# A change to a kernel

A Trainium2 kernel in Tile. Each change is traced through the code before it is run; then its result is given, and at the end why.

## The inputs

From the reference program:

~~~python
D_MODEL = 1024
BATCH = 1
SEQ = 1024
DEPTH = 2
CHUNK = 64
N_EVEN = (DEPTH + 1) // 2
N_ODD = DEPTH // 2
NORM_EPS = 1e-6
RW_WIDTH = D_MODEL // 2
RW_HEAD = 64
RW_HEADS = RW_WIDTH // RW_HEAD
RW_DECAY_LORA = 64
RW_AAA_LORA = 64
RW_GATE_LORA = 128
RW_COLS = 3 * RW_WIDTH + RW_DECAY_LORA + RW_AAA_LORA + RW_GATE_LORA
RW_LN_EPS = 64e-5
MB_WIDTH = D_MODEL // 2
MB_HEAD = 64
MB_HEADS = MB_WIDTH // MB_HEAD
MB_GROUPS = 2
MB_STATE = 128
MB_CONV = 4
MB_CONV_CH = MB_WIDTH + 2 * MB_GROUPS * MB_STATE
MB_COLS = MB_WIDTH + MB_CONV_CH + MB_HEADS
MB_NORM_EPS = 1e-5
EVEN_COLS = RW_COLS + MB_COLS
EVEN_OUT = RW_WIDTH + MB_WIDTH
ML_HEADS = 8
ML_V_WIDTH = D_MODEL
ML_QK_WIDTH = D_MODEL // 2
ML_DV = ML_V_WIDTH // ML_HEADS
ML_DQK = ML_QK_WIDTH // ML_HEADS
ML_GATE_CAP = 15.0
ODD_COLS = 2 * ML_QK_WIDTH + 2 * ML_V_WIDTH + 2 * ML_HEADS
N_MEM = 256
XA_HEADS = 4
XA_HEAD = D_MODEL // XA_HEADS
D_FF = 4 * D_MODEL
kernel_name = 'hybrid_rwkv7_mamba2_mlstm_trunk'
~~~

The reference program's inputs, by name, type and shape:

~~~text
x: float32 [1, 1024, 1024]
mem: float32 [1, 256, 1024]
norm_mix_pre: float32 [2, 1024]
norm_mix_post: float32 [2, 1024]
norm_xa_pre: float32 [2, 1024]
norm_xa_post: float32 [2, 1024]
norm_mem: float32 [2, 1024]
norm_ff_pre: float32 [2, 1024]
norm_ff_post: float32 [2, 1024]
xa_wq: float32 [2, 1024, 1024]
xa_wk: float32 [2, 1024, 1024]
xa_wv: float32 [2, 1024, 1024]
xa_wo: float32 [2, 1024, 1024]
ff_up: float32 [2, 1024, 4096]
ff_down: float32 [2, 4096, 1024]
ev_w_in: float32 [1, 1024, 3336]
ev_w_out: float32 [1, 1024, 1024]
rw_mu: float32 [1, 1792]
rw_w0: float32 [1, 512]
rw_w2: float32 [1, 64, 512]
rw_a0: float32 [1, 512]
rw_a2: float32 [1, 64, 512]
rw_g2: float32 [1, 128, 512]
rw_k_k: float32 [1, 512]
rw_k_a: float32 [1, 512]
rw_r_k: float32 [1, 8, 64]
rw_ln_w: float32 [1, 512]
rw_ln_b: float32 [1, 512]
mb_conv_w: float32 [1, 4, 1024]
mb_conv_b: float32 [1, 1024]
mb_dt_bias: float32 [1, 8]
mb_A_log: float32 [1, 8]
mb_D: float32 [1, 8]
mb_norm_w: float32 [1, 512]
ml_w_in: float32 [1, 1024, 3088]
ml_w_out: float32 [1, 1024, 1024]
ml_b_gates: float32 [1, 16]
ml_norm_w: float32 [1, 1024]
~~~

## The kernel

This version passes the check below. Parts that the changes do not touch are left out, as marked.

~~~python
import math
from contextlib import ExitStack
import numpy as np
import concourse.bass as bass
import concourse.tile as tile
from concourse import mybir
from concourse._compat import with_exitstack
F32 = mybir.dt.float32
F32R = mybir.dt.float32r
AF = mybir.ActivationFunctionType
ALU = mybir.AluOpType
P = 128
T = 1024
D = 1024
NT = T // P
NK = D // P
CH = 64
NCH = T // CH
NORM_EPS = 1e-6
RW_LN_EPS = 64e-5
# ... lines 21 to 28 stand in the diff
    c = np.zeros((P, C_N), np.float32)
    p = np.arange(P)
    s = p % CH
    t = np.arange(CH)
    c[:, C_ID:C_ID + P] = np.eye(P)
# ... lines 34 to 45 stand in the diff
class Trunk:
    def __init__(self, ctx, tc, A):
        self.ctx, self.tc, self.nc, self.A = ctx, tc, tc.nc, A
        nc = self.nc
        self.uid = 0
        self.pt = 0.0
        self.lag = 1.0
        self.wx, self.raw_n = None, 0
        q = "GSSSA"
        self.st0, self.st1, self.ld1, self.ld2, self.ldw = [{"S": nc.sync, "G": nc.gpsimd, "A": nc.scalar}[c].dma_start for c in q]
        self.streams = []
        self.cp = self.pool(ctx, "const")
        self.sm = self.pool(ctx, "small", 4)
        self.ed = self.pool(ctx, "edge", 2)
        self.wr = self.pool(ctx, "wr", 2)
        self.pd = ctx.enter_context(tc.tile_pool(name="pd", bufs=2, space=bass.MemoryType.PSUM))
        self.pm = ctx.enter_context(tc.tile_pool(name="pm", bufs=2, space=bass.MemoryType.PSUM))
        self.ps_n, self.ps_apart = 0, False
        self.dram = ctx.enter_context(tc.tile_pool(name="scratch", bufs=1, space=bass.MemoryType.DRAM))
        self.ct = self.cp.tile([P, C_N], F32, name="ct")
        nc.sync.dma_start(self.ct[:], A["consts"])
        self.pc = self.cp.tile([P, Q_N], F32, name="pc")
        nc.sync.dma_start(self.pc[:], A["pcols"])
        self.nh = self.cp.tile([P, 8], F32, name="nh")
        nc.gpsimd.memset(self.nh[:], -0.5)
        self.ident = self.ct[:, C_ID:C_ID + P]
        self.bones = self.ct[:, C_ONE:C_ONE + P]
    def n(self, s):
        self.uid += 1
        return f"{s}_{self.uid}"
    def pool(self, ctx, name, bufs=1, side=None):
        return ctx.enter_context(self.tc.tile_pool(name=self.n(name), bufs=bufs, reuse_waits="tile", side=side))
    def scratch(self, shape, dt=F32):
        nm = self.n("scr")
        return self.dram.tile(shape, dt, name=nm, tag=nm)
    def xtp(self, pool):
        return [pool.tile([P, NK, T], F32R, name=self.n(s), tag=s) for s in ("xth", "xtl")]
# ... lines 83 to 87 left out
    def psm(self, chain=False):
        self.ps_n += 1
        tag = "pk" if (chain if self.ps_apart else self.ps_n % 2) else "pm"
        return self.pm.tile([P, 512], F32, name=self.n("pm"), tag=tag)
    def bg(self, gen, lat=0.0, first=False, ahead=0):
        s = [self.pt + lat, gen, self.pt, ahead]
        if first:
            self.streams.insert(0, s)
        else:
            self.streams.append(s)
    def _ready(self, s):
        r = s[0]() if callable(s[0]) else s[0]
        return None if r is None else max(r, s[2])
    def _step(self, s):
        try:
# ... lines 103 to 107 left out
            s[0] = y if callable(y) else self.pt + y * self.lag
            s[2] = self.pt
        except StopIteration:
            self.streams.remove(s)
    def tick(self):
        again = True
        while again:
            again = False
            for s in self.streams:
                r = self._ready(s)
                if r is not None and r <= self.pt:
# ... lines 119 to 121 left out
    def until(self, cond):
        while not cond():
            best = None
            for s in self.streams:
                r = self._ready(s)
                if r is not None and (best is None or r < best[0]):
                    best = (r, s)
            assert best is not None, "streams wait for each other"
            self.pt = max(self.pt, best[0])
# ... lines 131 to 133 left out
    def mm(self, out, lhsT, rhs, start=True, stop=True):
        n = 1
        for _, c in rhs.ap[1:]:
            n *= c
        if lhsT.dtype == F32R:
            self.pt += max(0.1225, n / 2400 + 0.003)
        else:
            self.pt += max(0.1, 4 * n / 2400 + 0.02)
        self.nc.tensor.matmul(out, lhsT=lhsT, rhs=rhs, start=start, stop=stop)
    def tr(self, out, in_, ident=None):
        self.pt += 0.1225
        self.nc.tensor.transpose(out, in_, self.ident if ident is None else ident)
    def mm3(self, out, a, b, start, stop):
        self.mm(out, a[0], b[0], start, False)
        self.mm(out, a[0], b[1], False, False)
        self.mm(out, a[1], b[0], False, stop)
# ... lines 150 to 153 left out
    def weights(self, src, scale=None, zero=None, into=None, raw=None):
        nc = self.nc
        self.raw_n += 1
        pool = self.wx if self.wx is not None and self.raw_n % 3 == 0 else self.wr
        if raw is None:
            raw = pool.tile([P, 1024], F32, name=self.n("wr"), tag="wr")
        if zero is not None:
# ... lines 161 to 164 left out
        if into is None:
# ... lines 166 to 169 left out
        if scale is None:
            self.split(w[0], w[1], raw[:])
        else:
            nc.scalar.activation(w[0], raw[:], AF.Copy, scale=scale)
            nc.vector.scalar_tensor_tensor(w[1], raw[:], scale, w[0].bitcast(F32), ALU.mult, ALU.subtract)
        return w
    def wstream(self, specs, ahead=1):
        got = []
        def load(i):
            while len(got) <= min(i, len(specs) - 1):
                s = specs[len(got)]
                got.append(self.weights(**s) if isinstance(s, dict) else self.weights(s))
        def get(i):
            load(i + ahead)
# ... lines 184 to 193 left out
        ps = self.psd()
# ... lines 195 to 205 left out
    def rstd(self, ss, n, eps, cols=1):
        nc = self.nc
        r1 = self.sm.tile([P, cols], F32, name=self.n("r1"), tag=f"r1{cols}")
        nc.gpsimd.tensor_scalar(r1[:], ss, 1.0 / n, eps, ALU.mult, ALU.add)
        r2 = self.sm.tile([P, cols], F32, name=self.n("r2"), tag=f"r2{cols}")
        nc.gpsimd.tensor_tensor(r2[:], r1[:], self.nh[:, :cols], ALU.pow)
        return r2
    def rms(self, src, junk, n=1024):
        ss = self.sm.tile([P, 1], F32, name=self.n("ss"), tag="ss")
        self.nc.scalar.activation(junk, src, AF.Square, accum_out=ss[:])
        return self.rstd(ss[:], n, NORM_EPS)
    def gain(self, row):
        g = self.ed.tile([P, D], F32, name=self.n("gain"), tag="gain", bufs=2)
        self.nc.sync.dma_start(g[:], row_bcast(row, D))
        return g
    def transpose_split(self, x, hi, lo):
        for h in range(2):
            ps = self.psm()
            for j in range(4):
                self.tr(ps[:, 128 * j:128 * j + 128], x[:, 512 * h + 128 * j:512 * h + 128 * j + 128])
            v = ps[:].rearrange("p (k t) -> p k t", t=128)
            self.split(hi[:, 4 * h:4 * h + 4, :], lo[:, 4 * h:4 * h + 4, :], v)
    def prenorm(self, x, gain, xn=None):
        if xn is None:
            xn = self.ed.tile([P, D], F32, name=self.n("xn"), tag="xn")[:]
        r = self.rms(x[:], xn)
        self.nc.vector.scalar_tensor_tensor(xn, x[:], r[:], gain[:], ALU.mult, ALU.mult)
        return xn
    def postnorm(self, ps, xsrc, xdst, gain, y=None):
        nc = self.nc
        xo = self.ed.tile([P, D], F32, name=self.n("xo"), tag="xo")
        nc.sync.dma_start(xo[:], xsrc)
        if y is None:
            y = self.ed.tile([P, D], F32, name=self.n("y"), tag="xn")[:]
        r = self.rms(ps, y)
        nc.vector.scalar_tensor_tensor(y, ps, r[:], gain[:], ALU.mult, ALU.mult)
        nc.vector.tensor_tensor(xo[:], xo[:], y, ALU.add)
        self.st0(xdst, xo[:])
        return xo
    def load_norm(self, src, gain, tiles, cond, free, done):
        yield cond
        x = self.ed.tile([P, D], F32, name=self.n("x"), tag="xo")
        self.nc.sync.dma_start(x[:], src)
        xn = self.prenorm(x, gain)
# ... lines 250 to 252 left out
        self.transpose_split(xn, hi, lo)
        done[0] += 1
    def tail_norm(self, xo, gain, hi, lo, done, lat=5.0, xn=None):
        xn = self.prenorm(xo, gain, xn)
        yield lat
        self.transpose_split(xn, hi, lo)
        done[0] += 1
    def memside(self, l, KP, VP, p1, p2, wx, ahead):
        nc, A = self.nc, self.A
        both = l == 0
# ... lines 263 to 285 left out
        for mt in range(2):
            self.bg(turn_mem(mt))
        self.tick()
        specs = []
        for w in ("xa_wk", "xa_wv", "xa_wqT", "xa_wo") if both else ("xa_wk", "xa_wqT", "xa_wv", "xa_wo"):
            for k in range(NK):
                d = dict(src=A[w][l, 128 * k:128 * k + 128, :])
                if w in ("xa_wk", "xa_wv"):
                    d["scale"] = gm[:, k:k + 1]
                specs.append(d)
        ws = self.wstream(specs, ahead)
        self.until(lambda: done[0] == 2)
        def kv_of(i, w0):
# ... lines 299 to 307 left out
            for mt in range(2):
                kv = p2.tile([P, D], F32, name=self.n("kv"), tag="kv")
                sc = rs[mt][:, i:i + 1]
                if mt:
                    nc.scalar.activation(kv[:], ps[mt][:], AF.Copy, scale=sc)
# ... lines 313 to 315 left out
                self.bg(turn(kv, th[:, :, sl], tl[:, :, sl]), 3.0 + mt)
            ths.append((th, tl))
        def fold(i, w0):
            th, tl = ths[i]
            self.until(lambda: cnt[1] >= 2 * i + 2)
            for h in range(4):
                w = [ws(w0 + 2 * h), ws(w0 + 1 + 2 * h)]
                for mt in range(2):
# ... lines 324 to 342 left out
                    nc.scalar.copy(o[:], ps[:])
# ... lines 344 to 348 left out
        for n_, (f, i) in enumerate(steps):
            f(i, NK * n_)
        self.wx = None
    def mix_tile(self, ps, col, out):
        nc = self.nc
        nc.scalar.activation(out, ps[:], AF.Copy, scale=self.omu[:, col:col + 1])
        nc.vector.scalar_tensor_tensor(out[:, 1:], ps[:, :T - 1], self.pc[:, Q_MU + col:Q_MU + col + 1], out[:, 1:], ALU.mult, ALU.add)
    def newton(self, x, y, u, eng=None):
# ... lines 357 to 359 left out
        nc.vector.tensor_scalar(u, u, -0.5, 1.5, ALU.mult, ALU.add)
        nc.vector.tensor_tensor(y, y, u, ALU.mult)
    def rw_pair(self, p, km, rm, vm, lora, wa, rm64, pool, pt, S):
        nc, pc = self.nc, self.pc
        mul, add = ALU.mult, ALU.add
        col = lambda q: pc[:, q + p:q + p + 1]
        nt = lambda s: self.ed.tile([P, T], F32, name=self.n(s), tag=s)
# ... lines 367 to 369 left out
        sg, a, sq = nt("xo"), nt("gain"), nt("xn")
        for rows, dst, q in ((slice(0, 64), sg, Q_W0), (slice(64, 128), a, Q_A0)):
            for sl in H:
                ps = self.psm()
                self.mm(ps[:], wa[rows, 128 * p:128 * p + 128], lora[rows, sl])
                nc.scalar.activation(dst[:, sl], ps[:], AF.Sigmoid, bias=col(q))
        nc.scalar.activation(sq[:], km[:], AF.Square, scale=col(Q_KK))
        L = nt("xo")
        v3 = lambda x: x.rearrange("p (c t) -> p c t", t=CH)
        nc.vector.tensor_tensor_scan(L[:], rm64[:], sg[:], 0.0, mul, add)
        rkw = self.sm.tile([P, P], F32, name=self.n("rkw"), tag="rkw", bufs=1)
        nc.gpsimd.tensor_scalar(rkw[:], self.bones, col(Q_RK), None, mul)
        yield 2.0
        for sl in H:
            ps = self.psm()
            self.mm(ps[:], self.bones, sq[:, sl])
            nc.vector.tensor_scalar(sq[:, sl], ps[:], 1e-24, None, ALU.max)
        y = nt("xn")
        u = pt.tile([P, T], F32, name=self.n("u"), tag="tmp")
        nc.scalar.activation(y[:], sq[:], AF.Ln)
        nc.scalar.activation(y[:], y[:], AF.Exp, scale=-0.5)
        ar = pool.tile([P, 2, T], F32, name=self.n("ar"), tag="ar")
        eP = ar[:, 1, :]
        nc.scalar.activation(eP, L[:], AF.Exp, scale=-CDEC)
        eN = nt("gain")
        nc.scalar.activation(eN[:], L[:], AF.Exp, scale=CDEC)
        self.newton(sq[:], y[:], u[:])
        yield 4.0
        kn = nt("xo")
        nc.vector.scalar_tensor_tensor(kn[:], km[:], col(Q_KK), y[:], mul, mul)
        bt = nt("xn")
        nc.vector.tensor_tensor(bt[:], kn[:], a[:], mul)
        nc.vector.tensor_tensor(bt[:], bt[:], eN[:], mul)
        yield 3.5
        nc.vector.scalar_tensor_tensor(v3(ar[:, 0, :])[:, :, 1:], v3(kn[:])[:, :, 1:], -1.0, v3(eP)[:, :, 0:CH - 1], mul, mul)
        nc.gpsimd.tensor_scalar(v3(ar[:, 0, :])[:, :, 0], v3(kn[:])[:, :, 0], -1.0, None, mul)
        nc.gpsimd.tensor_copy(self.PC[:, p, :], v3(eP)[:, :, CH - 1])
        nc.gpsimd.tensor_tensor(eP, rm[:], eP, mul)
        k2 = nt("xn")
        nc.scalar.activation(k2[:], a[:], AF.Identity, scale=col(Q_KA), bias=self.oka[:, p:p + 1])
        nc.vector.tensor_tensor(k2[:], k2[:], km[:], mul)
        yield 3.5
        kt = nt("xo")
        nc.vector.tensor_tensor(kt[:], k2[:], eN[:], mul)
        nc.gpsimd.tensor_tensor(k2[:], k2[:], rm[:], mul)
        self.km_free[0] += 1
# ... lines 416 to 423 stand in the diff
                rows = slice(CH * j, CH * j + CH)
                for x in range(2):
                    self.ld1(s[rows, :, x ^ j, :], D4[p, rows, 2 * i + x, :].rearrange("p (c t) -> p c t", t=CH))
        yield 10.0
        bv = nt("xn")
        for sl in H:
            ps = self.psm()
            self.mm(ps[:], rkw[:], k2[:, sl])
            nc.vector.tensor_tensor(bv[:, sl], ps[:], vm[:, sl], mul)
        self.vm_free[0] += 1
        self.st1(S["BV"][:, :, p, :].rearrange("w p t -> p w t"), bv[:].rearrange("p (w t) -> p w t", t=P))
        muv = self.ct[:, C_MU:C_MU + P].unsqueeze(1).broadcast_to([P, 4, P])
        for g in range(4):
            cg = slice(4 * g, 4 * g + 4)
            yield 2.5
            pss = [self.psm() for _ in range(2)]
            for c in range(4):
                for j in range(2):
                    s = slice(CH * j, CH * j + CH)
                    cc = 4 * g + c
                    self.mm(pss[j][:, P * c:P * c + P], st[0][s, cc].rearrange("p a t -> p (a t)"), ar[s, :, CH * cc:CH * cc + CH])
            AB = pt.tile([P, 2, 4, P], F32, name=self.n("AB"), tag="tmp")
            for j in range(2):
                nc.vector.tensor_tensor(AB[:, j], pss[j][:].rearrange("p (c t) -> p c t", t=P), muv, mul)
                self.st1(S["ABK"][cg, :, p, j, :].rearrange("c p t -> p c t"), AB[:, j])
            for i, s in enumerate(st):
                ps = self.psm()
                for c in range(4):
                    self.tr(ps[:, P * c:P * c + P], s[:, 4 * g + c].rearrange("p a t -> p (a t)"))
                tm = pool.tile([P, 4, P], F32, name=self.n("tm"), tag=f"tm{i}")
                nc.scalar.copy(tm[:].rearrange("p c t -> p (c t)"), ps[:])
                self.st1(S["TM"][i, cg, :, p, :].rearrange("c p t -> p c t"), tm[:])
        self.rw_done[0] += 1
    def rw_inverse(self, q, pool, pt, S):
# ... lines 458 to 460 left out
        block = lambda s: self.ed.tile([P, B, B], F32, name=self.n(s), tag="xo") if q else pool.tile([P, B, B], F32, name=self.n(s), tag=s)
# ... lines 462 to 473 left out
        for i in range(1, B):
            if i < 8 and i % 4 == 1 or i >= 8:
                pr = pt.tile([P, B, B], F32, name=self.n("pr"), tag="tmp")
            pv = pr[:, :i, :i]
            nc.vector.tensor_tensor(pv, Ts[:, :i, :i].rearrange("p k j -> p j k"), As[:, :i, i].unsqueeze(1).broadcast_to([P, i, i]), ALU.mult)
            nc.vector.tensor_reduce(Ts[:, i, :i], pv, mybir.AxisListType.X, ALU.add)
# ... lines 480 to 482 left out
        for n_, x in enumerate((Ts, As)):
            for a in range(2):
                for j in range(2):
                    r0 = 64 * a + 32 * j
                    for b in range(2):
                        dst = S["T"][n_, :, CH * j + B * b:CH * j + B * b + B, 2 * q + a, B * b:B * b + B]
                        (nc.scalar if b else nc.sync).dma_start(dst, x[r0 + 16 * b:r0 + 16 * b + 16])
        self.inv_done[0] += 1
        self.inv_t = self.pt + 5.0
    def rw_chunk(self, c, S, pool, sgd, g2):
        nc, ct = self.nc, self.ct
        mul, add = ALU.mult, ALU.add
        w, x = divmod(c, 2)
        cs = slice(CH * x, CH * x + CH)
        NB = 2
# ... lines 498 to 509 stand in the diff
        self.ld2(BK[:].rearrange("p a j t -> p a (j t)"), S["TM"][0, c])
# ... lines 511 to 517 stand in the diff
        ps = self.psm()
        pv = q4(ps[:, :256])
        ps2 = self.psm()
        pv2 = q4(ps2[:, :256])
        for a, j, s, o in heads:
            self.mm(pv[s, a], AB[s, a, j, 0:CH], Tn[s, a])
# ... lines 524 to 530 stand in the diff
        ps = self.psm()
# ... lines 532 to 561 stand in the diff
            pv = q4(ps[:, :256])
            for a, j, s, o in heads:
                self.mm(pv[s, a], BK[:, a, j], UV[:, a, j])
            S1 = pool.tile([P, 4, CH], F32, name=self.n("S"), tag="S")
            pcb = self.PC[:, :, c].unsqueeze(2).broadcast_to([P, 4, CH])
            if S0 is None:
                nc.vector.tensor_tensor(S1[:], pv, pcb, mul)
            else:
                nc.vector.tensor_tensor(S1[:], pv, S0[:], add)
                nc.vector.tensor_tensor(S1[:], S1[:], pcb, mul)
            self.S0, self.S_c, self.S_t = S1, c + 1, self.pt + 1.2
# ... lines 573 to 615 stand in the diff
        nc.vector.tensor_tensor(yc, yc, ps[:], mul)
        self.st1(S["Y"][w, 0], yc)
        self.rp_done[0] += 1
    def yts(self, w):
        if w not in self.yt:
            self.yt[w] = [self.yp.tile([P, NK, P], F32R, name=self.n(s), tag=s) for s in ("yth", "ytl")]
            self.yt_n[w] = 0
        return self.yt[w]
    def yt_part(self, w):
        self.yt_n[w] += 1
        self.yt_t[w] = self.pt + 1.5
    def mb_conv(self, i, ps, pool, S):
        nc, pc = self.nc, self.pc
        e = pool.tile([P, T], F32, name=self.n("ce"), tag="cv")
        col = lambda k: pc[:, Q_CW + 4 * i + k:Q_CW + 4 * i + k + 1]
        nc.scalar.activation(e[:], ps[:], AF.Identity, scale=col(3), bias=pc[:, Q_CB + i:Q_CB + i + 1])
        for d in (1, 2, 3):
            nc.vector.scalar_tensor_tensor(e[:, d:], ps[:, :T - d], col(3 - d), e[:, d:], ALU.mult, ALU.add)
        sg = pool.tile([P, T], F32, name=self.n("cs"), tag="cv")
        nc.scalar.activation(sg[:], e[:], AF.Sigmoid)
        nc.gpsimd.tensor_tensor(e[:], e[:], sg[:], ALU.mult)
        self.st1(S["XBC"][:, :, i, :].rearrange("w p t -> p w t"), e[:].rearrange("p (w t) -> p w t", t=P))
    def rm128(self, pool):
        r = pool.tile([8, T], F32, name=self.n("rm128"), tag="tmp")
# ... lines 640 to 642 left out
    def mb_dt(self, ps, pool, S):
        nc, pc = self.nc, self.pc
        nt = lambda s: pool.tile([8, T], F32, name=self.n(s), tag="cv")
        A8 = self.sm.tile([8, 1], F32, name=self.n("A8"), tag="A8")
        nc.scalar.activation(A8[:], pc[0:8, Q_S + 1:Q_S + 2], AF.Exp)
        nc.vector.tensor_scalar(A8[:], A8[:], -1.0, None, ALU.mult)
        x = nt("ce")
        nc.vector.tensor_scalar(x[:], ps[0:8, :], pc[0:8, Q_S:Q_S + 1], None, ALU.add)
        e = nt("cs")
        nc.vector.scalar_tensor_tensor(e[:], x[:], -1.0, x[:], ALU.mult, ALU.max)
        nc.scalar.activation(e[:], e[:], AF.Exp, scale=-1.0)
        nc.scalar.activation(e[:], e[:], AF.Ln, bias=1.0)
        nc.vector.scalar_tensor_tensor(x[:], x[:], 0.0, e[:], ALU.max, ALU.add)
        self.st1(S["AD"][1], x[:])
        nc.vector.tensor_scalar(e[:], x[:], A8[:], None, ALU.mult)
        r = self.rm128(pool)
        nc.vector.tensor_tensor_scan(x[:], r[:], e[:], 0.0, ALU.mult, ALU.add)
        self.st1(S["AD"][0], x[:])
    def mb_z(self, t, xt, ws, pool, S):
        nc = self.nc
        ts = slice(P * t, P * t + P)
        ps = self.psm()
# ... lines 665 to 671 left out
        self.st1(S["Z"][t], sg[:])
    def mb_window(self, w, S, Db, pool):
        nc, ct = self.nc, self.ct
        mul, add, sub = ALU.mult, ALU.add, ALU.subtract
        ws = slice(P * w, P * w + P)
        b64 = lambda x: x.unsqueeze(2).broadcast_to([P, 8, CH])
        h8 = lambda x: x.rearrange("p (h c) -> p h c", h=8)
        nt = lambda s: pool.tile([P, 512], F32, name=self.n(s), tag=s, bufs=1)
        yield lambda: 0.0 if self.mw_s[0] >= w else None
        xbc = pool.tile([P, 8, P], F32, name=self.n("xbc"), tag="xbc", bufs=1)
        self.ld2(xbc[:], S["XBC"][w])
        z = nt("z")
        self.ld2(z[:], S["Z"][w])
        aB = pool.tile([P, 8, P], F32, name=self.n("aB"), tag="aB", bufs=1)
        ad = S["AD"][0, :, ws]
        self.ld2(aB[:], bass.AP(ad.tensor, ad.offset, [[0, P], [T, 8], [1, P]]))
        a8 = pool.tile([8, 2, P], F32, name=self.n("a8"), tag="a8", bufs=1)
        self.ld2(a8[:], S["AD"][:, :, ws].rearrange("a h t -> h a t"))
        yield 4.5
        ps = self.psm()
        for i in range(2):
            self.tr(ps[:, 8 * i:8 * i + 8], a8[:, i, :], self.ident[0:8, 0:8])
        aT = self.sm.tile([P, 2, 8], F32, name=self.n("aT"), tag="aT")
        nc.vector.tensor_copy(aT[:].rearrange("p a h -> p (a h)"), ps[:, 0:16])
        ps = self.psm()
        for i in range(4):
            self.tr(ps[:, 128 * i:128 * i + 128], xbc[:, i, :])
        xdt, y = nt("xdt"), pool.tile([P, 512], F32, name=self.n("my"), tag="my")
        nc.vector.tensor_tensor(h8(xdt[:]), h8(ps[:]), b64(aT[:, 1, :]), mul)
        nc.vector.tensor_tensor(h8(y[:]), h8(ps[:]), b64(Db[:]), mul)
        ps = self.psm()
        for g in range(2):
            self.tr(ps[:, 128 * g:128 * g + 128], xbc[:, 4 + g, :])
        for g in range(2):
            self.mm(ps[:, 256 + 128 * g:384 + 128 * g], xbc[:, 4 + g, :], xbc[:, 6 + g, :])
        Bt = pool.tile([P, 2, P], F32, name=self.n("Bt"), tag="Bt", bufs=1)
        nc.scalar.copy(Bt[:].rearrange("p g n -> p (g n)"), ps[:, :256])
        CB = pool.tile([P, 2, P], F32, name=self.n("CB"), tag="CB", bufs=1)
        cau = ct[:, C_CAU:C_CAU + P]
        nc.vector.tensor_tensor(CB[:], ps[:, 256:].rearrange("p (g t) -> p g t", g=2), cau.unsqueeze(1).broadcast_to([P, 2, P]), mul)
        ea = self.sm.tile([P, 3, 8], F32, name=self.n("ea"), tag="ea")
        nc.scalar.activation(ea[:, 0, :], aT[:, 0, :], AF.Exp)
        nc.vector.tensor_tensor(ea[:, 1, :], aB[:, :, P - 1], aT[:, 0, :], sub)
        nc.scalar.activation(ea[:, 1, :], ea[:, 1, :], AF.Exp)
        nc.scalar.activation(ea[:, 2, :], aB[:, :, P - 1], AF.Exp)
# ... lines 717 to 719 left out
        nc.scalar.activation(G[:], G[:], AF.Exp)
        for g in range(2):
            gs = slice(4 * g, 4 * g + 4)
            nc.vector.tensor_tensor(G[:, gs, :], G[:, gs, :], CB[:, g, :].unsqueeze(1).broadcast_to([P, 4, P]), mul)
        xde = nt("xde")
        nc.gpsimd.tensor_tensor(h8(xde[:]), h8(xdt[:]), b64(ea[:, 1, :]), mul)
        yield 6.0
        M0 = self.M0
        if w < NT - 1:
            ps = self.psm()
            for g in range(2):
                c = slice(256 * g, 256 * g + 256)
                self.mm(ps[:, c], Bt[:, g, :], xde[:, c])
            M1 = pool.tile([P, 512], F32, name=self.n("M"), tag="M")
            if M0 is None:
                nc.vector.tensor_copy(M1[:], ps[:])
            else:
                nc.gpsimd.tensor_tensor(h8(M1[:]), h8(M0[:]), b64(ea[:, 2, :]), mul)
                nc.vector.tensor_tensor(M1[:], M1[:], ps[:], add)
            self.M0 = M1
        ps = self.psm()
        for h in range(8):
            c = slice(CH * h, CH * h + CH)
            self.mm(ps[:, c], G[:, h, :], xdt[:, c])
        nc.vector.tensor_tensor(y[:], y[:], ps[:], add)
        if M0 is not None:
            ps = self.psm()
            for g in range(2):
                c = slice(256 * g, 256 * g + 256)
                self.mm(ps[:, c], xbc[:, 6 + g, :], M0[:, c])
            t = nt("xde")
            nc.vector.tensor_tensor(h8(t[:]), h8(ps[:]), b64(ea[:, 0, :]), mul)
            nc.gpsimd.tensor_tensor(y[:], y[:], t[:], add)
        nc.gpsimd.tensor_tensor(y[:], y[:], z[:], mul)
        self.mw_s[0] += 1
        ss = self.sm.tile([P, 2], F32, name=self.n("ss2"), tag="ss2")
        jk = nt("xde")
        for g in range(2):
            c = slice(256 * g, 256 * g + 256)
            nc.scalar.activation(jk[:, c], y[:, c], AF.Square, accum_out=ss[:, g:g + 1])
        r = self.rstd(ss[:], 256, MB_EPS, 2)
# ... lines 761 to 764 left out
        ps = self.psm()
        for i in range(4):
            self.tr(ps[:, 128 * i:128 * i + 128], y[:, 128 * i:128 * i + 128])
        nc.scalar.copy(y[:], ps[:])
        self.st1(S["Y"][w, 1], y[:])
        self.mb_done[0] += 1
    def mix_join(self, w, S):
        yield lambda: 0.0 if self.op_done[0] >= w - 1 and self.mw_done[0] >= w and self.rp_done[0] > w and self.mb_done[0] > w else None
        y = self.wr.tile([P, NK, P], F32, name=self.n("yr"), tag="wr")
        nc = self.nc
        self.ld2(y[:].rearrange("p (a k) t -> p a (k t)", a=2), S["Y"][w].rearrange("a p t -> p a t"))
        yield 3.0
        yt = self.yts(w)
        self.split(yt[0][:], yt[1][:], y[:])
        self.yt_part(w)
        self.mw_done[0] += 1
    def outproj(self, w, wo, x_in, x_out, gain):
        ts = slice(P * w, P * w + P)
        yt = self.yt.pop(w)
        ps = self.psd()
        for h in range(2):
            sl = slice(512 * h, 512 * h + 512)
            for k in range(NK):
                self.mm3(ps[:, sl], (yt[0][:, k, :], yt[1][:, k, :]), (wo[k][0][:, sl], wo[k][1][:, sl]), k == 0, k == NK - 1)
        self.postnorm(ps[:], x_in[ts, :], x_out[ts, :], gain)
# ... lines 790 to 796 stand in the diff
        self.km_free, self.vm_free, self.mw_s = [0], [0], [0]
        self.S_c, self.S_t, self.inv_t = 0, 0.0, 0.0
        self.rw_done, self.inv_done, self.ck_done, self.mw_done, self.mb_done = [0], [0], [0], [0], [0]
        self.yt, self.yt_n, self.yt_t = {}, {}, {}
        self.rp_done, self.op_done = [0], [0]
        far = ExitStack()
        self.wb = self.pool(near, "wb", 2, sides[0])
        pt = self.pool(near, "tmp", 2, sides[0])
        pq = self.pool(far, "mq", 1, sides[1])
        self.omu = pq.tile([P, 14], F32, name="omu")
        nc.vector.tensor_scalar(self.omu[:], pc[:, Q_MU:Q_MU + 14], -1.0, 1.0, ALU.mult, ALU.add)
        self.oka = pq.tile([P, 4], F32, name="oka")
        nc.vector.tensor_scalar(self.oka[:], pc[:, Q_KA:Q_KA + 4], -1.0, 1.0, ALU.mult, ALU.add)
        self.PC = pq.tile([P, 4, NCH], F32, name="PC")
        sgd = pq.tile([P, T], F32, name="sgd")
        order = [12, 13]
# ... lines 813 to 821 left out
        lora = p1.tile([P, T], F32, name="lora")
# ... lines 823 to 827 left out
        rm64 = p1.tile([P, T], F32, name="rm64")
# ... lines 829 to 832 left out
        def zeros():
            for c in range(0, NCH, 4):
                for i in range(2):
                    nc.sync.dma_start(S["T"][i, c:c + 4].rearrange("c p a t -> p c (a t)"), zt[:].unsqueeze(1).broadcast_to([P, 4, 256]))
                    yield 12.0
        self.bg(zeros(), 20.0)
        self.mix_tile(pss[0], 12, lora)
        nc.scalar.activation(lora[0:64, :], lora[0:64, :], AF.Tanh)
        self.mix_tile(pss[1], 13, sgd)
        nc.scalar.activation(sgd[:], sgd[:], AF.Sigmoid)
        for q in range(2):
            self.bg(self.rw_inverse(q, p2, pt, S))
        m = []
        def chunks():
            yield lambda: 0.0 if self.rw_done[0] == 4 and self.inv_done[0] >= 1 else None
            c1.close()
            closed[0] = 1
            self.ps_apart = True
# ... lines 851 to 856 stand in the diff
            p = self.pool(far, "w3", 2, sides[1])
            self.yp = self.pool(far, "yt", 2, sides[1])
            Db = p.tile([P, 8], F32, name="Db", bufs=1)
            nc.sync.dma_start(Db[:], row_bcast(A["mb_D"][0], 8))
            for w in range(NT):
                self.bg(self.mb_window(w, S, Db, p))
            for w in range(NT):
                self.bg(self.mix_join(w, S))
        dense, closed = [0], [0]
        self.bg(chunks())
        ws.load(2)
        for n_, i in enumerate(order[2:]):
            w = ws(2 + n_)
            ws.load(3 + n_)
            ps = self.fm(w, xt)
            if i < 14:
                s = ("rm", "km", "vm")[i // 4]
                self.until(lambda: self.vm_free[0] >= i % 4 if s == "vm" else self.km_free[0] >= i % 4 - 1)
                t = p2.tile([P, T], F32, name=self.n(s), tag=s, bufs=1 if s == "vm" else 2)
                self.mix_tile(ps, i, t[:])
                m.append(t)
                if len(m) == 3:
                    self.bg(self.rw_pair(i % 4, m[0], m[1], m[2], lora, wa, rm64, p2, pt, S), first=True)
                    m = []
            else:
                self.mb_conv(i - 14, ps, pt, S)
        w = ws(nw)
        self.until(lambda: closed[0])
        with ExitStack() as ctx:
            pz = self.pool(ctx, "zw", 2, sides[1])
            zw = []
            for j in range(2):
                z = pz.tile([P, 2, 1024], F32R, name=self.n("zw"), tag="zw")
                zw.append(self.weights(A["ev_z"][2 + j], into=(z[:, 0, :], z[:, 1, :])))
            ps = self.fm(w, xt)
            zw = [ws(nw + 1), ws(nw + 2)] + zw
            self.mb_dt(ps, pt, S)
            for t in range(NT):
                self.mb_z(t, xt, zw, pt, S)
# ... lines 896 to 905 left out
        sc = [None if k < 4 else pc[:, Q_MBN + k - 4:Q_MBN + k - 3] for k in range(NK)]
# ... lines 907 to 910 left out
    def mix_end(self, l, near, far, sides, pw, src, scales, x_in, x_out):
        wo = self.w8(pw)
        n = [0]
        def load():
            for k in range(NK):
                self.weights(src[0, P * k:P * k + P, :], scale=scales[k], into=wo[k])
                n[0] += 1
                yield 1.2
        self.bg(load(), first=True)
# ... lines 920 to 922 left out
        for w in range(NT):
            self.until(lambda: self.yt_n.get(w) == 1)
            self.pt = max(self.pt, self.yt_t[w])
# ... lines 926 to 928 left out
    def ml_gates(self, ps, pool, S):
        nc, pc = self.nc, self.pc
        mul, add, sub = ALU.mult, ALU.add, ALU.subtract
        nt = lambda s, n=8: pool.tile([n, T], F32, name=self.n(s), tag=s, bufs=1)
        gs = nt("gs", 40)
        bg = self.sm.tile([40, 1], F32, name=self.n("bg"), tag="bg")
        nc.vector.tensor_scalar(bg[:], pc[0:40, Q_S + 2:Q_S + 3], 1.0 / GATE_CAP, None, mul)
        nc.scalar.activation(gs[:], ps[0:40, :], AF.Tanh, scale=1.0 / GATE_CAP, bias=bg[:])
        nc.vector.tensor_scalar(gs[:], gs[:], GATE_CAP, None, mul)
        e = nt("ge", 40)
        nc.vector.scalar_tensor_tensor(e[32:40], gs[32:40], -1.0, gs[32:40], mul, ALU.max)
        nc.scalar.activation(e[32:40], e[32:40], AF.Exp, scale=-1.0)
        nc.scalar.activation(e[32:40], e[32:40], AF.Ln, bias=1.0)
        nc.vector.scalar_tensor_tensor(e[32:40], gs[32:40], 0.0, e[32:40], ALU.min, sub)
        lf = nt("lf")
        nc.sync.dma_start(lf[:], e[32:40, :])
        li = gs[0:8, :]
        m = nt("gm")
        nc.vector.tensor_tensor_scan(m[:], lf[:], li, 0.0, add, ALU.max)
        rm = nt("rm")
# ... lines 949 to 951 left out
        b = nt("gb")
        nc.vector.tensor_tensor_scan(b[:], rm[:], lf[:], 0.0, mul, add)
        bm = nt("bm")
# ... lines 955 to 959 left out
        si = nt("rm")
        mp = self.sm.tile([8, 8], F32, name=self.n("mp"), tag="mp")
        nc.vector.memset(mp[:], 0.0)
        nc.vector.tensor_copy(mp[:, 1:8], w8(m[:])[:, 0:7, P - 1])
        nc.vector.tensor_tensor(w8(si[:]), w8(bm[:]), mp[:].unsqueeze(2).broadcast_to([8, 8, P]), add)
        nc.scalar.activation(si[:], si[:], AF.Exp)
        nc.sync.dma_start(S["G"][1], si[:])
        ws = nt("gb")
        nc.vector.tensor_tensor(w8(ws[:]), w8(lb[:]), w8(bm[:])[:, :, P - 1:P].broadcast_to([8, 8, P]), add)
        nc.scalar.activation(ws[:], ws[:], AF.Exp)
        nc.sync.dma_start(S["G"][3], ws[:])
        nc.scalar.activation(m[:], m[:], AF.Exp, scale=-1.0)
        nc.sync.dma_start(S["G"][4], m[:])
    def ml_window(self, w, S, pool):
        nc, ct = self.nc, self.ct
        mul, add = ALU.mult, ALU.add
# ... lines 976 to 984 left out
        nc.sync.dma_start(G[:], bass.AP(ap.tensor, ap.offset, [[0, P], [T, 8], [1, P]]))
        sib = pool.tile([P, 4, P], F32, name=self.n("sib"), tag="sib")
        for j in range(2):
            ap = S["G"][1, j:8, ws]
            nc.sync.dma_start(sib[CH * j:CH * j + CH], bass.AP(ap.tensor, ap.offset, [[0, CH], [2 * T, 4], [1, P]]))
# ... lines 990 to 993 left out
        ps = self.psm()
        for i in range(3):
            self.tr(ps[:, 8 * i:8 * i + 8], g3[:, i, :], self.ident[0:8, 0:8])
        gT = self.sm.tile([P, 3, 8], F32, name=self.n("gT"), tag="gT")
        nc.vector.tensor_copy(gT[:].rearrange("p a h -> p (a h)"), ps[:, 0:24])
        for h in range(8):
            nc.vector.tensor_scalar(G[:, h, :], G[:, h, :], gT[:, 0, h:h + 1], 1.0, add, ALU.min)
        nc.scalar.activation(G[:], G[:], AF.Exp)
        cau = ct[:, C_CAU:C_CAU + P].unsqueeze(1)
        nc.gpsimd.tensor_tensor(G[:], G[:], cau.broadcast_to([P, 8, P]), mul)
        qs = pool.tile([P, 4, P], F32, name=self.n("qs"), tag="qs", bufs=1)
        if w > 0:
            nc.vector.tensor_tensor(qs[:], qk[:, 0], sib[:], mul)
        hs = lambda h: slice(CH * (h % 2), CH * (h % 2) + CH)
        ps = self.psm()
        for a in range(4):
            self.tr(ps[:, P * a:P * a + P], qk[:, 1, a, :])
        kw = pool.tile([P, 8, CH], F32, name=self.n("kw"), tag="kw", bufs=1)
        if w < NT - 1:
            nc.vector.tensor_tensor(kw[:], ps[:].rearrange("p (h c) -> p h c", h=8), gT[:, 1, :].unsqueeze(2).broadcast_to([P, 8, CH]), mul)
        yield 5.5
        pss = [self.psm() for _ in range(2)]
        for h in range(8):
            i = h // 2
            self.mm(pss[h % 2][:, P * i:P * i + P], qk[hs(h), 1, i, :], qk[hs(h), 0, i, :])
        for g, ps in enumerate(pss):
# ... lines 1020 to 1023 left out
        if w < NT - 1:
            C1 = pool.tile([P, 4, P + 1], F32, name=self.n("C"), tag="C")
            for g0, gn in ((0, 2), (2, 2)):
                ps = self.psm()
                pv = ps[:, :gn * (P + 1)].rearrange("p (a v) -> p a v", v=P + 1)
                for i in range(gn):
                    for j in range(2):
                        h = 2 * (g0 + i) + j
                        self.mm(pv[hs(h), i, :], kw[:, h, :], v1[:, h, :])
                if C0 is None:
                    nc.vector.tensor_copy(C1[:, g0:g0 + gn, :], pv)
                else:
                    for i in range(gn):
                        a = g0 + i
                        nc.vector.scalar_tensor_tensor(C1[:, a, :], C0[:, a, :], sib[:, a, P - 1:P], pv[:, i, :], mul, add)
# ... lines 1039 to 1041 left out
        y = self.ed.tile([P, 8, P], F32, name=self.n("ly"), tag="xn")
        so = self.ed.tile([P, 8, P], F32, name=self.n("so"), tag="xo")
        nc.sync.dma_start(so[:].rearrange("p h v -> p (h v)"), S["O"][w])
        dn = self.sm.tile([P, 2, 8], F32, name=self.n("dn"), tag="dn")
        for g0, gn in ((0, 3), (1, 3), (6, 1), (7, 1)):
            ps = self.psm()
            pv = ps[:, :gn * (P + 1)].rearrange("p (h v) -> p h v", v=P + 1)
            for i in range(gn):
                h = g0 + 2 * i
                self.mm(pv[:, i, :], G[:, h, :], v1[:, h, :], True, C0 is None)
                if C0 is not None:
                    self.mm(pv[:, i, :], qs[hs(h), h // 2, :], C0[hs(h), h // 2, :], False, True)
            c = slice(g0, g0 + 2 * gn - 1, 2)
            nc.vector.tensor_scalar(dn[:, 0, c], pv[:, :, P], -1.0, None, mul)
            nc.vector.tensor_tensor(dn[:, 0, c], dn[:, 0, c], pv[:, :, P], ALU.max)
            nc.vector.tensor_tensor(dn[:, 0, c], dn[:, 0, c], gT[:, 2, c], ALU.max)
            nc.vector.reciprocal(dn[:, 1, c], dn[:, 0, c])
            nc.vector.tensor_tensor(y[:, c, :], pv[:, :, 0:P], dn[:, 1, c].unsqueeze(2).broadcast_to([P, gn, P]), mul)
        self.mw_y[0] += 1
        ss = self.sm.tile([P, 8], F32, name=self.n("ss8"), tag="ss8")
        for h in range(8):
            nc.scalar.activation(G[:, h, :], y[:, h, :], AF.Square, accum_out=ss[:, h:h + 1])
        r = self.rstd(ss[:], P, NORM_EPS, 8)
# ... lines 1065 to 1072 left out
    def mixer1(self, xt, near, sides, prev, x_in, x_out, cond, _):
        nc, A, pc = self.nc, self.A, self.pc
        S = {"QK": self.scratch([NT, P, 2, 4, P]), "V": self.scratch([NT, P, D]), "O": self.scratch([NT, P, D]), "G": self.scratch([5, 8, T])}
# ... lines 1076 to 1078 left out
        self.rp_done, self.op_done = [0], [0]
# ... lines 1080 to 1140 left out
    def xattn(self, l, near, sides, pw, xa, x_in, x_out, KP, VP):
# ... lines 1142 to 1149 left out
        def pt(t):
# ... lines 1151 to 1170 left out
        for t in range(NT):
# ... lines 1172 to 1180 left out
            sm = self.sm.tile([P, 4], F32, name=self.n("sm"), tag="sm")
            pr.append(self.wr.tile([P, 1024], F32, name=self.n("p"), tag="wr") if t < 2 else p1.tile([P, 1024], F32, name=self.n("p"), tag=f"p{t}"))
# ... lines 1183 to 1187 left out
            pv = pr[t][:].rearrange("p (h m) -> p h m", m=256)
# ... lines 1189 to 1214 left out
    def mlp(self, l, xt, qx, side, x_in, x_out, cond, l_next=None):
# ... lines 1216 to 1248 left out
        def add(ps, t, h, c):
# ... lines 1250 to 1281 left out
        for ps, (t, h) in zip(pss, th):
# ... lines 1283 to 1373 left out
~~~

## The check

Each version is built for the chip and then run in the instruction-level simulator with its race detector on. The run must end, and the outputs must be finite and agree with the reference within bounds. A version can fail by a data race, a semaphore race, a deadlock, NaN or inf, wrong values, a read of memory that it has not written, or a refusal by the build. The simulator fills memory that was never written with NaN and refuses most reads of bytes that still belong to an earlier tile. Tile gives a tile its slot at its first write; tiles of one tag take their slots in the order in which the code first writes them, while other ready work may be reordered; a deadlock over slots is found when the kernel is built.

## Change 1, to the kernel above

~~~diff
--- before.py
+++ after.py
@@ -21,8 +21,8 @@
 MB_EPS = 1e-5
 GATE_CAP = 15.0
 CDEC = math.exp(-0.5)
-C_ID, C_ONE, C_MU, C_M1, C_LEV, C_CAU, C_I64 = 0, 128, 256, 384, 448, 768, 896
-C_N = 960
+C_ID, C_ONE, C_MU, C_CAU, C_LEV = 0, 128, 256, 384, 512
+C_N = 576
 Q_MU, Q_W0, Q_A0, Q_KK, Q_KA, Q_RK, Q_LW, Q_LB, Q_CW, Q_CB, Q_MBN, Q_MLN, Q_S = 0, 14, 18, 22, 26, 30, 34, 38, 42, 74, 82, 86, 94
 Q_N = 97
 def const_table():
@@ -34,12 +34,8 @@
     c[:, C_ONE:C_ONE + P] = (p[:, None] // CH) == (p[None, :] // CH)
     c[:, C_MU:C_MU + CH] = s[:, None] < t[None, :]
     c[:, C_MU + CH:C_MU + 2 * CH] = s[:, None] <= t[None, :]
-    c[:, C_M1:C_M1 + CH] = (s[:, None] // 2 == t[None, :] // 2) & (s[:, None] < t[None, :])
-    for i, m in enumerate((2, 4, 8, 16, 32)):
-        r = (s[:, None] // (2 * m) == t[None, :] // (2 * m)) & ((s[:, None] // m) % 2 == 1) & ((t[None, :] // m) % 2 == 0)
-        c[:, C_LEV + CH * i:C_LEV + CH * (i + 1)] = r
+    c[:, C_LEV:C_LEV + CH] = ((s[:, None] // 32) % 2 == 1) & ((t[None, :] // 32) % 2 == 0)
     c[:, C_CAU:C_CAU + P] = p[:, None] <= p[None, :]
-    c[:, C_I64:C_I64 + CH] = s[:, None] == t[None, :]
     return c
 def row_bcast(ap, n, parts=P):
     return bass.AP(ap.tensor, ap.offset, [[0, parts], [1, n]])
@@ -416,8 +412,8 @@
         D4 = S["FM"]
         for i, x in enumerate((bt, kt, ar[:, 0, :], vm)):
             self.st1(D4[p, :, i, :], x[:] if i != 2 else x)
-        for x in range(2):
-            self.st1(S["AR"][:, :, p, x].rearrange("w p t -> p w t"), ar[:, x].rearrange("p (w t) -> p w t", t=P))
+        self.st1(S["AR0"][:, :, p].rearrange("c p t -> p c t"), v3(ar[:, 0]))
+        self.st1(S["AR1"][:, :, p].rearrange("w p t -> p w t"), ar[:, 1].rearrange("p (w t) -> p w t", t=P))
         st = [pool.tile([P, NCH, 2, CH], F32, name=self.n(s), tag=s) for s in ("bk", "av")]
         for i, s in enumerate(st):
             for j in range(2):
@@ -498,12 +494,16 @@
         q4 = lambda v: v.rearrange("p (a t) -> p a t", a=4)
         nt = lambda s, b=None: pool.tile([P, 4, CH], F32, name=self.n(s), tag=s, bufs=b)
         heads = [(a, j, slice(CH * j, CH * j + CH), slice(CH - CH * j, 2 * CH - CH * j)) for a in range(4) for j in range(2)]
-        yield lambda: 0.0 if self.ck_done[0] >= c + 1 - NB and self.rp_done[0] >= w - 2 else None
+        yield lambda: 0.0 if self.ck_done[0] >= c + 1 - NB and self.rp_done[0] >= w - 1 else None
         if x == 0:
-            self.ar = pool.tile([P, 4, 2, P], F32, name=self.n("car"), tag="car")
-            self.ld2(self.ar[:], S["AR"][w])
-            self.yw = pool.tile([P, 4, P], F32, name=self.n("yw"), tag="yw", bufs=3)
-        ar, yw = self.ar, self.yw
+            self.ar1 = pool.tile([P, 4, P], F32, name=self.n("car"), tag="car")
+            self.ld2(self.ar1[:], S["AR1"][w])
+            self.yw = pool.tile([P, 8, CH], F32, name=self.n("yw"), tag="yw")
+        ar1, yw = self.ar1, self.yw
+        ar0, TB = self.diag[c % 2]
+        hs = (slice(0, CH), slice(CH, P))
+        for j in range(2):
+            self.ld2(ar0[hs[j], :, j, :], S["AR0"][c, hs[j]])
         AB = pool.tile([P, 4, 2, P], F32, name=self.n("cAB"), tag="cAB")
         self.ld2(AB[:], S["ABK"][c])
         BK = pool.tile([P, 4, 2, CH], F32, name=self.n("cBK"), tag="cBK")
@@ -511,7 +511,7 @@
         UV = pool.tile([P, 4, 2, CH], F32, name=self.n("cUV"), tag="cUV")
         self.ld2(UV[:].rearrange("p a j t -> p a (j t)"), S["TM"][1, c])
         yield lambda: self.inv_t if self.inv_done[0] == 2 else None
-        Tn, TT = nt("cT"), nt("cTT")
+        Tn, TT = nt("cT", 1), nt("cTT")
         self.ld2(Tn[:], S["T"][0, c])
         self.ld2(TT[:], S["T"][1, c])
         yield 4.5
@@ -524,7 +524,7 @@
         for a, j, s, o in heads:
             self.mm(pv2[s, a], AB[o, a, j, 0:CH], UV[o, a, j])
         X = nt("cR")
-        nc.vector.tensor_tensor(X[:], pv, ct[:, C_LEV + 4 * CH:C_LEV + 5 * CH].unsqueeze(1).broadcast_to([P, 4, CH]), mul)
+        nc.vector.tensor_tensor(X[:], pv, ct[:, C_LEV:C_LEV + CH].unsqueeze(1).broadcast_to([P, 4, CH]), mul)
         akv = nt("akv")
         nc.scalar.copy(akv[:], pv2)
         yield 1.0
@@ -532,30 +532,26 @@
         pv = q4(ps[:, :256])
         for a, j, s, o in heads:
             self.mm(pv[s, a], X[s, a], TT[s, a])
-        nc.vector.tensor_tensor(TT[:], pv, TT[:], add)
+        for j in range(2):
+            nc.vector.tensor_tensor(TB[hs[j], :, j, :], pv[hs[j]], TT[hs[j]], add)
         yield lambda: self.S_t if self.S_c == c else None
         S0 = self.S0
         R = akv
+        bd = lambda t, a: t[:, a].rearrange("p j t -> p (j t)")
         if S0 is not None:
             ps = self.psm(True)
             pv = q4(ps[:, :256])
-            for a, j, s, o in heads:
-                self.mm(pv[s, a], ar[s, a, 0, cs], S0[s, a])
+            for a in range(4):
+                self.mm(pv[:, a], bd(ar0, a), S0[:, a])
             R = nt("cR")
             nc.vector.tensor_tensor(R[:], pv, akv[:], add)
             yield 0.8
         ps = self.psm(True)
         pv = q4(ps[:, :256])
-        for a, j, s, o in heads:
-            self.mm(pv[s, a], TT[s, a], R[s, a])
+        for a in range(4):
+            self.mm(pv[:, a], bd(TB, a), R[:, a])
         nc.scalar.copy(UV[0:CH, :, 0, :], pv[0:CH])
         nc.vector.tensor_copy(UV[CH:, :, 1, :], pv[CH:])
-        if S0 is not None:
-            ps2 = self.psm(True)
-            pv2 = q4(ps2[:, :256])
-            for a, j, s, o in heads:
-                self.mm(pv2[s, a], S0[s, a], ar[s, a, 1, cs])
-            nc.scalar.copy(yw[:, :, cs], pv2)
         yield 0.8
         if c < NCH - 1:
             ps = self.psm(True)
@@ -573,43 +569,39 @@
         ps = self.psm(True)
         pv = q4(ps[:, :256])
         for a, j, s, o in heads:
-            self.mm(pv[s, a], UV[:, a, j], AB[:, a, j, CH:])
-        if S0 is not None:
-            nc.vector.tensor_tensor(yw[:, :, cs], yw[:, :, cs], pv, add)
-        else:
-            nc.scalar.copy(yw[:, :, cs], pv)
+            if S0 is not None:
+                self.mm(pv[s, a], ar1[s, a, cs], S0[s, a], True, False)
+            self.mm(pv[s, a], AB[:, a, j, CH:], UV[:, a, j], S0 is None, True)
+        for j in range(2):
+            nc.scalar.copy(yw[cs, j:8:2, :], pv[hs[j]])
         self.ck_done[0] += 1
         if x == 1:
-            self.bg(self.rw_post(w, yw, S, pool, sgd, g2), 1.0, ahead=0)
-    def rw_post(self, w, yw, S, pool, sgd, g2):
+            self.bg(self.rw_post(w, yw, S, sgd, g2), 1.0)
+    def rw_post(self, w, yw, S, sgd, g2):
         nc, pc = self.nc, self.pc
         mul, add = ALU.mult, ALU.add
-        f = lambda x: x.rearrange("p a t -> p (a t)")
         yield lambda: 0.0 if self.rp_done[0] >= w else None
         t1 = self.ed.tile([P, 2, 512], F32, name=self.n("pt"), tag="xo")
-        t2 = self.ed.tile([P, 2, 512], F32, name=self.n("pt"), tag="xn")
-        yc, bv, sq, y = t1[:, 0, :], t1[:, 1, :], t2[:, 0, :], t2[:, 1, :]
+        sq = self.ed.tile([P, 8, CH], F32, name=self.n("pt"), tag="xn")
+        yc, bv = t1[:, 0, :], t1[:, 1, :]
         self.ld2(bv, S["BV"][w].rearrange("p a t -> p (a t)"))
+        b64 = lambda x: x.unsqueeze(2).broadcast_to([P, 8, CH])
+        st = self.sm.tile([P, 2, 8], F32, name=self.n("st"), tag="st")
+        nc.vector.tensor_reduce(st[:, 0], yw[:], mybir.AxisListType.X, add)
+        nc.vector.tensor_scalar(st[:, 0], st[:, 0], -1.0 / CH, None, mul)
+        nc.vector.tensor_tensor(yw[:], yw[:], b64(st[:, 0]), add)
+        nc.scalar.activation(sq[:], yw[:], AF.Square)
+        nc.vector.tensor_reduce(st[:, 1], sq[:], mybir.AxisListType.X, add)
+        r = self.rstd(st[:, 1], CH, RW_LN_EPS, 8)
+        nc.vector.tensor_tensor(yw[:], yw[:], b64(r[:]), mul)
+        yield 6.0
         ps = self.psm()
-        self.mm(ps[:], self.bones, f(yw[:]))
-        nc.vector.scalar_tensor_tensor(yc, ps[:], -1.0 / CH, f(yw[:]), mul, add)
-        nc.scalar.activation(sq, yc, AF.Square)
-        yield 2.0
-        ps = self.psm()
-        self.mm(ps[:], self.bones, sq)
-        nc.vector.tensor_scalar(sq, ps[:], 1.0 / CH, RW_LN_EPS, mul, add)
-        nc.scalar.activation(y, sq, AF.Ln)
-        nc.scalar.activation(y, y, AF.Exp, scale=-0.5)
-        nc.vector.tensor_tensor(yc, yc, y, mul)
-        nc.vector.tensor_tensor(y, y, y, mul)
-        nc.vector.tensor_tensor(y, y, sq, mul)
-        nc.vector.tensor_scalar(y, y, -0.5, 1.5, mul, add)
-        nc.vector.tensor_tensor(yc, yc, y, mul)
+        for a in range(4):
+            self.tr(ps[:, 128 * a:128 * a + 128], yw[:, 2 * a:2 * a + 2].rearrange("p h v -> p (h v)"))
         for a in range(4):
             c = slice(128 * a, 128 * a + 128)
-            nc.vector.tensor_scalar(yc[:, c], yc[:, c], pc[:, Q_LW + a:Q_LW + a + 1], pc[:, Q_LB + a:Q_LB + a + 1], mul, add)
-        nc.gpsimd.tensor_tensor(yc, yc, bv, add)
-        yield 6.0
+            nc.scalar.activation(yc[:, c], ps[:, c], AF.Identity, scale=pc[:, Q_LW + a:Q_LW + a + 1], bias=pc[:, Q_LB + a:Q_LB + a + 1])
+        nc.vector.tensor_tensor(yc, yc, bv, add)
         ps = self.psm()
         for a in range(4):
             self.mm(ps[:, 128 * a:128 * a + 128], g2[:, 128 * a:128 * a + 128], sgd[:, 128 * w:128 * w + 128])
@@ -790,7 +782,7 @@
         self.op_done[0] += 1
     def mixer0(self, xt, near, sides, prev, x_in, x_out, cond, mem):
         nc, A, pc = self.nc, self.A, self.pc
-        S = {"FM": self.scratch([4, P, 4, T]), "AR": self.scratch([NT, P, 4, 2, P]), "BV": self.scratch([NT, P, 4, P]),
+        S = {"FM": self.scratch([4, P, 4, T]), "AR0": self.scratch([NCH, P, 4, CH]), "AR1": self.scratch([NT, P, 4, P]), "BV": self.scratch([NT, P, 4, P]),
              "ABK": self.scratch([NCH, P, 4, 2, P]), "TM": self.scratch([2, NCH, P, 4, P]), "T": self.scratch([2, NCH, P, 4, CH]),
              "Y": self.scratch([NT, 2, P, 512]), "XBC": self.scratch([NT, P, 8, P]), "Z": self.scratch([NT, P, 512]), "AD": self.scratch([2, 8, T])}
         self.S0 = self.M0 = None
@@ -851,6 +843,11 @@
             p = self.pool(far, "w2", 2, sides[1])
             g2 = p.tile([P, 512], F32, name="g2", bufs=1)
             nc.sync.dma_start(g2[:], A["rw_g2"][0])
+            self.diag = []
+            for i in range(2):
+                self.diag.append([p.tile([P, 4, 2, CH], F32, name=self.n(v), tag=f"{v}{i}", bufs=1) for v in ("car0", "cTB")])
+                for v in self.diag[i]:
+                    nc.gpsimd.memset(v[:], 0.0)
             for c in range(NCH):
                 self.bg(self.rw_chunk(c, S, p, sgd, g2))
             yield lambda: 0.0 if dense[0] else None
~~~

### Trace

1. The diff, hunk by hunk.
- Constants: `C_CAU` moves to 384, `C_LEV` to 512, `C_N` is 576. `C_M1`, `C_I64` and four level masks go.
- `rw_pair`: scratch `AR` becomes `AR0` [16,128,4,64] and `AR1` [8,128,4,128].
- `rw_chunk` head: the wait becomes `rp_done >= w - 1`. `yw` is [P,8,64] with the pool's 2 slots. `ar0` and `TB` come from `self.diag[c % 2]`.
- `cT` drops to one slot.
- The mask read moves to `C_LEV`.
- The `TT` update is written into `TB`. Two chain products become block-diagonal, K=128. The `ps2` block goes.
- Output: two matmuls accumulate in `pv[s, a]` with operands swapped, then two ScalarE copies fill `yw`.
- `rw_post`: statistics along the free axis, four transposes, affine on ScalarE.
- `mixer0`: scratch shapes, and four `diag` tiles zeroed by GpSimd.

2. Constants. The ranges are ID 0..127, ONE 128..255, MU 256..383, CAU 384..511, LEV 512..575, which matches 576. The old read at `C_LEV + 4 * CH` was m=32. Its extra term `s // 64 == t // 64` is always true for s, t below 64, so the new mask is the same. Any use of `C_M1` or `C_I64` in the left-out lines is not visible.

3. Scratch. `AR0[:, :, p]` as `p c t` is [128,16,64], the shape of `v3(ar[:, 0])`. `AR1[:, :, p]` is [128,8,128] on both sides. The chunks start only at `rw_done[0] == 4`, so every p is stored before the first `ld2`. For c=0, j=1 the load is `AR0[0, 64:128]` [64,4,64] into `ar0[64:128, :, 1, :]` [64,4,64].

4. Block-diagonal tiles. `bd(ar0, a)` is [128,128], with row (j,k) and column (j',t). The blocks with j≠j' are written by `nc.gpsimd.memset(v[:], 0.0)` and by nothing later. So `pv[(j',t), v]` sums over rows of half j' only, which is the old `mm(pv[s,a], ar[s,a,0,cs], S0[s,a])`. `TB` works the same way, its diagonal blocks being `pv[hs[j]] + TT[hs[j]]`. The SBUF input and the output start on the same partition, and there is one PSUM input. Both operands of these matmuls start at partition 0, a single row tile.

5. Reuse of `diag[c % 2]`. Can chunk c+2 load `ar0` before chunk c's matmul is traced? Chunk 2 waits for `ck_done >= 2 + 1 - 2 = 1`, chunk 15 for 14. The increment `self.ck_done[0] += 1` follows all of a chunk's reads, and chunks finish in order through `S_c == c`. The overwrite is traced later and ordered as a write after read on the same tile.

6. Slots. `yw` for w=2 is allocated once `rp_done >= 1`, so `rw_post(0)` has traced its last read of window 0's slot. Two slots suffice. `cT` has one slot: chunk c loads `Tn`, yields 4.5, then reads it. Chunk c+1's load waits for those matmuls, which need `TT` of chunk c, and that load stands directly after `Tn` of chunk c on the queue. No cycle follows from the printed lines.

7. Values of the output. The old result was S0ᵀ·ar1 + UVᵀ·AB in [v,t]. The new one is `ar1[s,a,cs]`ᵀ·`S0[s,a]` + `AB[:,a,j,CH:]`ᵀ·`UV[:,a,j]` in [t,v], its transpose. `yw[cs, j:8:2, :]` puts time on partition 64x+t and head 2a+j on the middle axis. The copies move partitions, for x=0, j=1 from 64..127 to 0..63. Both starts are quadrant starts.

8. Accumulation bits. For a=0, j=0 the first matmul has start set and clears the bank's bits on quadrants 0-1, then writes columns 0..63. The second adds onto the same columns. For a=1 the start clears those bits again, but the a=0 group is already closed and its data stay. The flags are sound.

9. Row tiles in that same loop. Do two TensorE writes from different row tiles reach one bank? For c=0, `S0` is None: only `AB[:, a, j, CH:]` runs, 128 rows from partition 0, one row tile. From c=1 on each head has two matmuls.
- j=0: `ar1[0:64, a, cs]` and `S0[0:64, a]` start at partition 0, output partitions 0..63. The K=128 matmul also starts at row 0.
- j=1: `ar1[64:128, a, cs]` and `S0[64:128, a]` start at partition 64, output partitions 64..127. The next instruction, `AB[:, a, 1, CH:]`, starts at row 0 and writes the same partitions 64..127, columns 0..63 for a=0, of the same `ps`.

The Trainium skill, "TensorE: Matmul & The Clock Gate", states that the row position is the start partition of the operands, so these two sit at row 64 and row 0. The Trainium skill, "PSUM — Partial Sum Buffer", states that different row tiles cannot access one bank at the same time and that software has to synchronise them. Both instructions are on TensorE, where Tile gives queue order only.

10. A possible closure. The K=128 matmul spans rows 64..127 as well, so the two overlap in the array, and the page's measurement concerns row tiles of one tiling mode. Whether a 64-row tile followed by a full-height matmul is held apart, the Trainium skill does not say. The passing `ml_window` has the reverse pair in one bank: `G[:, h, :]` with 128 rows, then `qs[hs(h), ...]` from row 64 for odd h. Its groups `(0, 3), (1, 3), (6, 1), (7, 1)` separate odd from even heads by bank. That places the hazard between disjoint row ranges, not between a half-height and a full-height matmul.

11. Disjoint ranges are therefore checked. The sequence for a=0 is rows 0..63 into quadrants 0-1, rows 0..127 into 0-1, rows 64..127 into 2-3, rows 0..127 into 2-3, then for a=1 rows 0..63 into 0-1. In each quadrant only one half-height tile ever writes: rows 0..63 into partitions 0..63, rows 64..127 into partitions 64..127. The rule is per bank and quadrant, and no quadrant receives two disjoint row tiles. The suspicion of step 9 is reduced to a residual risk.

12. `rw_post`. `yw` is complete when x=1 ends: both partition halves, heads 0..7. The mean over v is subtracted, and the variance goes through `rstd(st[:, 1], 64, RW_LN_EPS, 8)` with `nh[:, :8]`, which is 8 wide. Each transpose takes [128,128] and yields partition (j,v) by time, the old layout for `Q_LW`, `Q_LB` and `bv`. ScalarE alone reads that bank. `yc` is written in four pieces before the add. `t1` holds an `xo` slot across `yield 6.0`, whereas `sq` has its last read before the yield.

13. Space in `w2`. It gains 4×1024 bytes of `diag` and 256 bytes of `st` in `small`. It loses 4096 on `car`, 2048 on `yw` and 1024 on `cT`, and `ct` loses 1536. The total falls.

14. Weighing. Values, shapes and space agree. The riskiest new access is the j=1 pair into one PSUM tile. `pv[s, a]` ties each half-height row tile to its own quadrants. A smaller risk is a slot cycle on `cT` or `xo` under the new stream timing. The version is forecast to pass.

Verdict before the run: it passes the check (chance of passing: 70 in 100).

### Result

The version passed the check.

## Why change 1 passed

A near version failed with a data race:

~~~text
PsumBankConflict: PSUM bank conflict (core 0): PE WRITE(pm_675_4068) and the earlier PE WRITE(pm_675_4068) both use PSUM bank 5, partitions 64-95, and nothing orders them: the earlier instruction is PE instruction #2261 and engine PE is only synchronized with PE instructions through #2252. PSUM collision: two Tensor Engine matmuls from different row tiles (stationary operands at SBUF partitions 0 and 64, tiling mode 64x64) write the same PSUM bank quadrant (partitions 64-127 and 64-127) without ordering. The PE array runs different row tiles of one tiling mode concurrently; on trn2 this is NRT error 1004 (PSUM_COLLISION) at 4 or more fp32 columns per matmul and silently wrong sums at 1-2 col [cut]
~~~

From that version to this one:

~~~diff
--- before.py
+++ after.py
@@ -568,10 +568,11 @@
             self.S0, self.S_c, self.S_t = S1, c + 1, self.pt + 1.2
         ps = self.psm(True)
-        pv = ps[cs, :].rearrange("p (a j t) -> p a j t", a=4, j=2)
+        pv = q4(ps[:, :256])
         for a, j, s, o in heads:
             if S0 is not None:
-                self.mm(pv[:, a, j], ar1[s, a, cs], S0[s, a], True, False)
-            self.mm(pv[:, a, j], AB[:, a, j, CH:], UV[:, a, j], S0 is None, True)
-        nc.scalar.copy(yw[cs].rearrange("p h v -> p (h v)"), ps[cs, :])
+                self.mm(pv[s, a], ar1[s, a, cs], S0[s, a], True, False)
+            self.mm(pv[s, a], AB[:, a, j, CH:], UV[:, a, j], S0 is None, True)
+        for j in range(2):
+            nc.scalar.copy(yw[cs, j:8:2, :], pv[hs[j]])
         self.ck_done[0] += 1
         if x == 1:
~~~

The weakest place is the output loop of `rw_chunk`, where the change adds a half-height matmul to each head's accumulation: `self.mm(pv[s, a], ar1[s, a, cs], S0[s, a], True, False)`. Its operands start at SBUF partition 0 for j=0 and 64 for j=1, two row tiles writing one PSUM tile.

The deciding rule is in the message: two matmuls from different row tiles of one tiling mode may not write the same bank quadrant unordered. The Trainium skill, "PSUM — Partial Sum Buffer", reports that collision for one bank and quadrant, while the vendor guide it quotes forbids different row tiles the same bank outright; the message is narrower than that quote.

The output `pv[s, a]` uses the same slice `s` as the operands: rows 0..63 write only partitions 0..63, rows 64..127 only 64..127. The near version took `ps[cs, :]` and wrote `pv[:, a, j]`, so both j landed on the partitions of `cs`, 64..127 for x=1. That matches "stationary operands at SBUF partitions 0 and 64" and "partitions 64-127 and 64-127". The pair is likely the `ar1` matmuls of j=0 and j=1, first met at c=1, since c=0 has `S0` None. The price is two ScalarE copies into `yw[cs, j:8:2, :]`. Behaviour on the chip: not run.

The trace in hindsight. Step 11 decided it: each half-height row tile writes only its own quadrants through `pv[s, a]`, exactly what the near version lacked. Two statements are false by the printed code, though neither changes the forecast. Step 13 counts `diag` as 4×1024 bytes: a [P, 4, 2, CH] tile in F32 takes 2048 bytes per partition, so the four take 8192 and `w2` itself grows by 1024; with `st` and `ct` counted, the total still falls, by 256. Step 6 says that the matmuls reading `Tn` need `TT`: they read only `AB` and `Tn`. The pass settles, for the checker only, step 10's doubt about a 64-row matmul followed by a full-height one onto the same partitions, step 2's unseen uses of `C_M1` and `C_I64`, and the slot cycles on `cT` and `xo` from steps 6, 12 and 14. Step 2 rested on left-out lines. Step 10 inferred the hazard's reach from the passing `ml_window`; the message, naming row tiles of one tiling mode, supports that inference. Step 7's partition-moving copies were accepted without a cited rule.

To carry over. When a change adds matmuls of one tiling mode whose operands start at partitions 0 and 64 and write one PSUM tile, list the output partitions for each row tile and check that no bank quadrant receives both unordered. Queue order on TensorE does not separate row tiles of one tiling mode.
